# A change to a kernel

A Trainium2 kernel in raw Bass. Each change is traced through the code before it is run; then its result is given, and at the end why.

## The inputs

From the reference program:

~~~python
D_MODEL = 1024
BATCH = 1
SEQ = 256
DEPTH = 2
DEC_BATCH = 8
DEC_SEQ = 8
PAST_LEN = 1024
PAGE_SIZE = 128
N_MIXERS = 2
N_SWA_LAYERS = (DEPTH + 1) // 2
N_GLA_LAYERS = DEPTH // 2
SWA_HEAD_DIM = 64
SWA_HEADS = D_MODEL // SWA_HEAD_DIM
SWA_KV_HEADS = SWA_HEADS // 4
SWA_GROUP = SWA_HEADS // SWA_KV_HEADS
WINDOW = 128
SWA_BLOCK = 128
ROPE_THETA = 10000.0
GLA_HEADS = 4
GLA_KEY_DIM = D_MODEL // 2
GLA_VAL_DIM = D_MODEL
GLA_DK = GLA_KEY_DIM // GLA_HEADS
GLA_DV = GLA_VAL_DIM // GLA_HEADS
GLA_GATE_RANK = 16
GLA_GATE_NORMALIZER = 16.0
GLA_CHUNK = 64
N_EXPERTS = 64
TOP_K = 8
N_GROUPS = 8
TOPK_GROUPS = 4
EXPERT_FF = D_MODEL // 4
SHARED_FF = EXPERT_FF
ROUTED_SCALE = 2.5
MOE_BLOCK = 128
NORM_EPS = 1e-6
kernel_name = "hybrid_swa_gla_moe_adaln_step"
_drawn_inputs = setup_inputs
def setup_inputs(seed: int = 0) -> dict:
    key = jax.random.key(seed)
    ks = iter(jax.random.split(key, 40))
    f32 = jnp.float32
    def nrm(shape, scale):
        return jax.random.normal(next(ks), shape, f32) * scale
    D = D_MODEL
    qkv_w = (SWA_HEADS + 2 * SWA_KV_HEADS) * SWA_HEAD_DIM
    gla_in = 2 * GLA_KEY_DIM + 2 * GLA_VAL_DIM
    return {
        "x_prompt": nrm((BATCH, SEQ, D), 1.0),
        "x_sample": nrm((DEC_BATCH, DEC_SEQ, D), 1.0),
        "c_prompt": nrm((BATCH, D), 1.0),
        "c_sample": nrm((DEC_BATCH, D), 1.0),
        "cache_swa_k": nrm((N_SWA_LAYERS, DEC_BATCH, WINDOW, SWA_KV_HEADS, SWA_HEAD_DIM), 1.0),
        "cache_swa_v": nrm((N_SWA_LAYERS, DEC_BATCH, WINDOW, SWA_KV_HEADS, SWA_HEAD_DIM), 1.0),
        "state_gla": nrm((N_GLA_LAYERS, DEC_BATCH, GLA_HEADS, GLA_DK, GLA_DV), 0.5),
        "norm_mix_g": 1.0 + nrm((DEPTH, D), 0.05),
        "norm_ffn_g": 1.0 + nrm((DEPTH, D), 0.05),
        "final_g": 1.0 + nrm((D,), 0.05),
        "ada_w": nrm((DEPTH, D, 6 * D), 0.5 * D ** -0.5),
        "ada_b": nrm((DEPTH, 6 * D), 0.02),
        "swa_wqkv": nrm((N_SWA_LAYERS, D, qkv_w), D ** -0.5),
        "swa_sinks": nrm((N_SWA_LAYERS, SWA_HEADS), 0.5),
        "swa_wo": nrm((N_SWA_LAYERS, SWA_HEADS * SWA_HEAD_DIM, D), (SWA_HEADS * SWA_HEAD_DIM) ** -0.5),
        "gla_win": nrm((N_GLA_LAYERS, D, gla_in), D ** -0.5),
        "gla_wa1": nrm((N_GLA_LAYERS, D, GLA_GATE_RANK), D ** -0.5),
        "gla_wa2": nrm((N_GLA_LAYERS, GLA_GATE_RANK, GLA_KEY_DIM), GLA_GATE_RANK ** -0.5),
        "gla_ba": nrm((N_GLA_LAYERS, GLA_KEY_DIM), 0.1),
        "gla_norm_g": 1.0 + nrm((N_GLA_LAYERS, GLA_DV), 0.05),
        "gla_wo": nrm((N_GLA_LAYERS, GLA_VAL_DIM, D), GLA_VAL_DIM ** -0.5),
        "moe_router": nrm((DEPTH, D, N_EXPERTS), D ** -0.5),
        "moe_bias": nrm((DEPTH, N_EXPERTS), 0.01),
        "moe_wg": nrm((DEPTH, N_EXPERTS, D, EXPERT_FF), D ** -0.5),
        "moe_wu": nrm((DEPTH, N_EXPERTS, D, EXPERT_FF), D ** -0.5),
        "moe_wd": nrm((DEPTH, N_EXPERTS, EXPERT_FF, D), EXPERT_FF ** -0.5),
        "shared_wg": nrm((DEPTH, D, SHARED_FF), D ** -0.5),
        "shared_wu": nrm((DEPTH, D, SHARED_FF), D ** -0.5),
        "shared_wd": nrm((DEPTH, SHARED_FF, D), SHARED_FF ** -0.5),
    }
def setup_inputs(seed=0):
    import zlib
    import numpy as np
    out = dict(_drawn_inputs(seed))
    spreads = {}
    factors = {'swa_sinks': 7.515}
    for name, (base, spread) in spreads.items():
        noise = np.random.default_rng([zlib.crc32(name.encode()), seed]).standard_normal(out[name].shape)
        drawn = base * np.exp(spread * noise) if base else spread * noise
        out[name] = __import__('jax').numpy.asarray(drawn.astype(out[name].dtype))
    for name, factor in factors.items():
        out[name] = (out[name] * factor).astype(out[name].dtype)
    return out
~~~

## The kernel

This version passes the check below. Parts that the changes do not touch are left out, as marked.

~~~python
from contextlib import ExitStack
import concourse.bass as bass
import numpy as np
from concourse import mybir
F32 = mybir.dt.float32
F32R = mybir.dt.float32r
BF16 = mybir.dt.bfloat16
I32 = mybir.dt.int32
ALU = mybir.AluOpType
ACT = mybir.ActivationFunctionType
AX = mybir.AxisListType
P = 128
D = 1024
KC = D // P
SEQ = 256
DB, DT = 8, 8
NS = DB * DT
# ... lines 18 to 21 left out
HEADS, KVH, HD = 16, 4, 64
# ... lines 23 to 53 left out
PASSES = pass_plan()
NP = len(PASSES)
# ... lines 56 to 62 left out
CONSTS = dict(
    all=dict(ident=128, ones=128, slot=128, tie=64, token=448, part=6, ecol=1, keycol=1, keyrow=64, caprow=64, avg=128, fold=32, eps=1),
# ... lines 65 to 77 left out
def const_table():
# ... lines 79 to 88 left out
    put("eps", np.full((P, 1), EPS))
# ... lines 90 to 106 left out
    half = HD // 2
    inv = (np.float32(10000.0) ** (-np.arange(half, dtype=np.float32) / np.float32(half))).astype(np.float32)
# ... lines 109 to 133 left out
def laid_out(x):
# ... lines 135 to 154 left out
    out["shared_up"] = np.stack([blocks(np.concatenate([g, u], 1))[0] for g, u in zip(f["shared_wg"], f["shared_wu"])])
# ... lines 156 to 166 left out
class Flag:
# ... lines 168 to 173 left out
    def wait(self, eng, n=None):
        n = self.n if n is None else n
        if n > 0:
            eng.wait_ge(self.h, n)
def decoder_step(nc, a, debug=None):
    with ExitStack() as ctx:
        names = {}
        def sb(name, shape, dt=F32, c=ctx):
            names[name] = names.get(name, -1) + 1
            return c.enter_context(nc.sbuf_tensor(f"s_{name}_{names[name]}", shape, dt))
        def sem(name):
            return ctx.enter_context(nc.semaphore(name))
# ... lines 186 to 188 left out
        bank = [pair[i // 2][:, i % 2, :] for i in range(4)]
        ybank = ctx.enter_context(nc.psum_tensor("ybank", [P, 2, 512], F32))
        bank += [ybank[:, 0, :], ybank[:, 1, :]]
# ... lines 192 to 207 left out
        def cc(name):
            at, n = lay[name]
            part = next(p for p, (lo, hi) in const_range.items() if lo <= at < hi)
            lo = const_range[part][0]
            return csts[part][:, at - lo:at - lo + n]
# ... lines 213 to 219 left out
        ident, ones = cc("ident"), cc("ones")
# ... lines 221 to 253 left out
        spare = sb("spare", [P, 16])
        def squares(act, i):
            act.activation(spare[:, i:i + 1], cc("eps"), ACT.Sqrt)
# ... lines 257 to 262 left out
        def sums(pe, i, half, b):
            for m in range(4 * half, 4 * half + 4):
                pe.wait_ge(N["sq_full"], KC * i + m + 1)
                last = pe.matmul(b[32 * (m % 4):32 * (m % 4) + 32, 0:T], ones[:, 0:32], sq_of[i][:, m % 4, :], start=not half, stop=bool(half))
            last.then_inc(N["sum_psum"], 1)
        def mean(pe, i, b):
            pe.wait_ge(N["part_full"], i + 1)
            pe.matmul(b[:, 0:T], cc("avg"), part_of[i], start=True, stop=True).then_inc(N["mean_psum"], 1)
        def root(act, i, b):
            act.wait_ge(N["sum_psum"], 2 * i + 2)
# ... lines 273 to 278 stand in the diff
            dve.wait_ge(N["rstd_full"], i + 1)
        def scaled_dve(dve, i, scale, shift):
            s = sample_view(hT)
            dve.wait_ge(N["x_full"], KC * i)
            settled(dve, dve.tensor_tensor(s, sample_view(xT), bc_t(scale[:, :, 1:NC_]), ALU.mult))
# ... lines 284 to 306 left out
        def keep_awake(pe, b, n):
            for _ in range(n):
                pe.matmul(b[:, 0:P], ident, ones, start=True, stop=True)
        def ada_pair(i):
            return {1: (18, 19), 2: (20, 21), 3: (22, 23)}[i]
        def out_projection(i, slots, src, gate, scale, shift, ready):
            b_sum, seen = bank[2], {}
            @block.tensor
            def _(pe):
# ... lines 316 to 324 left out
                    who = item_used if m % 4 == 3 else proj_psum
                    seen[m] = (who.h, who.up(last))
                    if m == 5:
                        sums(pe, i, 0, b_sum)
                sums(pe, i, 1, b_sum)
# ... lines 330 to 343 stand in the diff
                for m in range(KC):
                    dve.wait_ge(*seen[m])
# ... lines 346 to 353 stand in the diff
        asb = []
        ADA_GROUPS = [(0, 1), (2, 3), (4, 5, 6), (7, 8, 9), (10, 11), (12, 13, 14), (15, 16, 17), (18, 19), (20, 21), (22, 23)]
        ADA_BANKS = [7, 5, 7, 6, 7, 7, 7, 5, 4, 5]
        group_of = {n: g for g, rounds in enumerate(ADA_GROUPS) for n in rounds}
        gain_after = [g for g, rounds in enumerate(ADA_GROUPS) if {3, 9, 15, 21} & set(rounds)]
        def ends_group(n):
            return n == ADA_GROUPS[group_of[n]][-1]
        def mod_at(n):
            g = group_of[n]
            return g + 1 + sum(x <= g for x in gain_after)
        def ada_bank(n):
            return bank[ADA_BANKS[group_of[n]]]
        def ada_part(pe, n):
# ... lines 367 to 370 left out
            if x == 0 and same:
                pe.wait_ge(A["mod_full"], mod_at(ADA_GROUPS[same[-1]][-1]))
# ... lines 373 to 379 left out
        def ada_copy(act, n):
            if ends_group(n):
                g = group_of[n]
                act.wait_ge(item_used.h, ada_used[n])
                act.copy(asb[g % 2][:, :], ada_bank(n)[:, :]).then_inc(A["copied"], 1)
        def ada_fold(pe, n):
            if ends_group(n):
                g = group_of[n]
                pe.wait_ge(A["copied"], g + 1)
                for j in range(4):
                    last = pe.matmul(ada_bank(n)[:, 32 * j:32 * j + 32], asb[g % 2][:, j * P:(j + 1) * P], cc("fold"), start=True, stop=True)
                last.then_inc(A["folded"], 1)
        def ada_mod(dve, n):
            if not ends_group(n):
                return
            g = group_of[n]
            rounds = ADA_GROUPS[g]
            (l, r), c = ROUNDS[rounds[0]], len(rounds)
            dve.wait_ge(A["folded"], g + 1)
            dve.tensor_tensor(mod[l][:, 4 * r:4 * (r + c), :].rearrange("p (x j) c -> p x j c", j=4),
                              ada_bank(n)[:, 0:P].rearrange("p (j n) -> p j n", n=32)[:, :, 0:NC_ * c].rearrange("p j (x c) -> p x j c", c=NC_),
                              vt1[:, 48 * l + 4 * r:48 * l + 4 * (r + c)].rearrange("p (x j) -> p x j", j=4).unsqueeze(3).to_broadcast([P, c, 4, NC_]),
                              ALU.add).then_inc(A["mod_full"], 1)
            if g in gain_after:
                first = any(ROUNDS[x][1] == 3 for x in rounds)
                sec, row = (1, V2_MIX + 8 * l) if first else (4, V2_FFN + 8 * l)
                s = mod[l][:, 8 * sec:8 * sec + 8, :]
                dve.wait_ge(A["mod_full"], mod_at(n) - 1)
                dve.scalar_tensor_tensor(s, s, 1.0, vt2[:, row:row + 8].unsqueeze(2).to_broadcast([P, KC, NC_]),
                                         ALU.add, ALU.mult).then_inc(A["mod_full"], 1)
                dve.wait_ge(A["mod_full"], mod_at(n))
        qkv_last = []
        def front():
# ... lines 413 to 416 left out
            with ExitStack() as c:
# ... lines 418 to 427 left out
                asb[:] = [sb(f"asb{i}", [P, 512], c=c) for i in range(2)]
# ... lines 429 to 494 left out
                def _(pe):
# ... lines 496 to 500 left out
                    for n in range(4):
                        ada_part(pe, n)
                        if n:
                            keep_awake(pe, bank[6], 5 if n == 2 else 3)
                        ada_fold(pe, n)
                    keep_awake(pe, bank[6], 5)
                    def ada_after(g):
                        if g > 1:
                            ada_fold(pe, 2 + g)
# ... lines 510 to 618 left out
                    for i in range(U + 3):
# ... lines 620 to 627 left out
                        if i - 1 in AT_SLOT:
                            ada_fold(pe, AT_SLOT[i - 1])
                        if i in (2, 3):
                            keep_awake(pe, bank[6], 5)
# ... lines 632 to 639 left out
                def _(act):
# ... lines 641 to 648 left out
                    for n in range(4):
                        ada_copy(act, n)
                    act.wait_ge(A["mod_full"], mod_at(3))
                    shifted_act(act, 0, mod[0][:, 8:16, :], mod[0][:, 0:8, :])
                    def token_out(g):
# ... lines 654 to 660 left out
                        for x in range(2 if g == 3 else 1):
# ... lines 662 to 668 left out
                            last = act.copy(o, i_)
# ... lines 670 to 673 left out
                    def turned_out(f):
# ... lines 675 to 678 left out
                        if part_ < 2 and t == 2:
                            last = act.copy(qs[:, :, part_, :, :].rearrange("p b g t -> p g b t"),
                                            b.rearrange("p (g x) -> p g x", x=P)[:, :, 0:NS].rearrange("p g (b t) -> p g b t", t=DT))
                        elif part_ < 2:
                            last = act.copy(qT[:, 4 * part_:4 * part_ + 4, t0:t0 + tn], b.rearrange("p (j t) -> p j t", t=P)[:, :, 0:tn])
                        else:
                            last = act.copy(kT[:, :, t0:t0 + tn], b.rearrange("p (j t) -> p j t", t=P)[:, 0:2, 0:tn])
                        last.then_inc(F["tr_out"], 1)
                    for g in range(6):
                        token_out(g)
                        if g:
                            ada_copy(act, 3 + g)
# ... lines 691 to 693 left out
                    ada_copy(act, 9)
# ... lines 695 to 697 left out
                    ada_copy(act, 10)
                    act.activation(spare[:, 8:9], cc("eps"), ACT.Exp)
                    for i in range(U + 3):
# ... lines 701 to 703 left out
                        if i < U:
# ... lines 705 to 707 left out
                            for h in range(nh):
                                last = act.activation(s[:, h, 0:nk + 1], s[:, h, 0:nk + 1], ACT.Exp, bias=q[:, 0, h:h + 1], accum_out=q[:, 1, h:h + 1])
                            last.then_inc(F["exp_full"], 1)
                        if 2 <= i < U + 2:
# ... lines 712 to 717 left out
                            if nh == 2:
                                j = nk // P
                                last = act.copy(pT[u % 2].rearrange("p (h j) t -> p h j t", h=2)[:, :, 0:j, :],
                                                b.rearrange("p (h j t) -> p h j t", h=2, t=P)[:, :, 0:j, :])
                            else:
                                act.copy(pT[u % 2][:, 0, :], b[:, 0:P])
                                last = act.copy(pT[u % 2][0:NS, 1, :], b[0:NS, P:2 * P])
                            last.then_inc(F["pT_full"], 1)
                        if i in AT_SLOT:
                            ada_copy(act, AT_SLOT[i])
                @block.vector
                def _(dve):
# ... lines 730 to 733 left out
                    for n in range(4):
                        ada_mod(dve, n)
# ... lines 736 to 739 left out
                    ada_mod(dve, 4)
                    ada_mod(dve, 5)
                    def rope(i, steps_=(0, 1, 2)):
# ... lines 743 to 752 left out
                        cos = cc("cos")[0:tn, 32 * t:32 * t + 32].unsqueeze(1).to_broadcast([tn, 20, 32])
                        sin = cc("sin")[0:tn, 32 * t:32 * t + 32].unsqueeze(1).to_broadcast([tn, 20, 32])
# ... lines 755 to 765 left out
                    ada_mod(dve, 6)
                    ada_mod(dve, 7)
# ... lines 768 to 770 left out
                    for n in (8, 9, 10):
                        ada_mod(dve, n)
                    dve.tensor_copy(upper_b[:, 0, :], cc("upper"))
                    dve.tensor_copy(upper_b[:, 1, :], cc("upper2"))
                    dve.tensor_copy(upper_b[:, 2, :], ones)
                    for i in range(U + 3):
                        if 2 <= i <= 4:
                            rope(2, (i - 2,))
                        if i < U:
# ... lines 780 to 784 left out
                            if kind == "prompt":
                                m = cc("mask1" if x else "mask0").unsqueeze(1).to_broadcast([P, 2, nk])
                                last = dve.scalar_tensor_tensor(s[:, :, 0:nk], bk[:, :, 0:nk], HD ** -0.5, m, ALU.mult, ALU.add)
                            else:
                                dve.scalar_tensor_tensor(s[:, 0, 0:P], bk[:, 0, 0:P], HD ** -0.5, cc("maskc"), ALU.mult, ALU.add)
                                last = dve.scalar_tensor_tensor(s[:, 0, P:P + NS], bk[:, 0, P:P + NS], HD ** -0.5,
                                                                cc("maskn")[:, 56 - DT * x:120 - DT * x], ALU.mult, ALU.add)
# ... lines 792 to 815 left out
                        if i - 1 in AT_SLOT:
                            ada_mod(dve, AT_SLOT[i - 1])
# ... lines 818 to 820 left out
        def gla():
            with ExitStack() as c:
# ... lines 823 to 854 left out
                asb[:] = [rs[:, 0, 512 * x:512 * x + 512] for x in range(2)]
# ... lines 856 to 862 left out
                def _(pool):
                    pool.wait_ge(S["acc_out"], 2)
# ... lines 865 to 910 left out
                def _(pe):
# ... lines 912 to 918 left out
                    pe.wait_ge(A["mod_full"], mod_at(21))
# ... lines 920 to 1034 left out
                def _(act):
                    act.wait_ge(G["a1_psum"], 1)
                    act.copy(a1T[:, :], bank[7][:, 0:T]).then_inc(G["a1_full"], 1)
# ... lines 1038 to 1041 left out
                    act.activation(b_[:, :, :], b_[:, :, :], ACT.Exp).then_inc(G["exp_full"], 1)
# ... lines 1043 to 1047 left out
                    def ke_exps(u):
# ... lines 1049 to 1053 left out
                        for x in range(2):
                            for i in range(4):
                                k0 = P * n + 64 * x
                                last = act.activation(ke[u % 2][:, x, i, 0:16 * (i + 1)], b_[:, h, k0:k0 + 16 * (i + 1)], ACT.Exp,
# ... lines 1058 to 1062 left out
                    act.activation(eb[:, :, :], b_[:, :, :], ACT.Exp)
                    act.activation(ks[:, :, :], b_[:, :, SEQ:T], ACT.Exp, scale=-1.0)
                    act.wait_ge(G["diff_full"], 1)
                    for x in (qe, kd[:, :, :, :], koff, qoff):
                        act.activation(x, x, ACT.Exp)
                    act.activation(kds[:, :, :], kds[:, :, :], ACT.Exp).then_inc(G["decay_full"], 1)
# ... lines 1069 to 1072 left out
                    for g in range(4):
                        for u in (2 * g, 2 * g + 1):
                            act.wait_ge(G["at_psum"], u + 1)
                            act.copy(kdt[:, u, :], bank[4 + u % 2][:, 0:P]).then_inc(G["kdt_full"], 1)
# ... lines 1077 to 1111 left out
                def _(dve):
# ... lines 1113 to 1119 left out
                    for h in range(GH):
                        dve.tensor_tensor_scan(b_[:, h, :], cc("reset"), g_[:, h, :], 0.0, ALU.mult, ALU.add).then_inc(G["b_full"], 1)
# ... lines 1122 to 1168 left out
                    tri = cc("tri")
# ... lines 1170 to 1181 left out
                    dve.tensor_tensor(ats[:, :, :], bank[6][0:NS, 0:GH * NS].rearrange("p (h t) -> p h t", h=GH),
                                      cc("tri8")[0:NS, :].unsqueeze(1).to_broadcast([NS, GH, NS]), ALU.mult).then_inc(G["samp_full"], 1)
                    def keys_by_row(i):
# ... lines 1185 to 1187 left out
                        dve.tensor_tensor(km2[0:NS, 512 * (i % 2):512 * (i % 2) + 512].rearrange("p (d n) -> p d n", d=4),
                                          bank[7][0:NS, h * P:(h + 1) * P].unsqueeze(1).to_broadcast([NS, 4, P]),
                                          cc("rowsel")[0:NS, 0:4].unsqueeze(2).to_broadcast([NS, 4, P]), ALU.mult)
# ... lines 1191 to 1264 left out
        SEMS = ("r_psum", "r_sig", "tok_psum", "tok_hi", "tok_lo", "sh_psum", "sh_silu", "sh_h", "topk_full",
                "cnt_psum", "pw_full", "pw_psum", "pwT_full", "perm_full", "sort_psum", "order_full", "h_kept",
                "sel_full", "fill_full", "fill_act", "fill_dve", "gu_full", "silu_full", "hh_full", "tr_full", "hT_full",
                "gt_full", "y_full", "y_high", "y_low", "acc_full", "acc_out", "acc_out2", "back_psum")
        S = {n: sem(n) for n in SEMS}
# ... lines 1270 to 1273 left out
        def expert_slots(l):
            for r in LOAD_ORDER:
# ... lines 1276 to 1283 left out
                last_item[s] = (S["gu_full"], l * NP + pass_of[r] + 1)
                last_dn[d] = (S["y_full"], 2 * (l * NP + pass_of[r] + 1))
# ... lines 1286 to 1302 left out
        def shared_stream(l):
            def gate_up(dst):
                return [(dst.rearrange("p k n -> p (k n)"), a["shared_up"][l])]
# ... lines 1306 to 1308 left out
        W0, W1, W2 = bank[7], bank[0], bank[1]
        acc = {(0, 0): bank[4], (0, 1): bank[5], (1, 0): bank[2], (1, 1): bank[3],
               (2, 0): bank[6][0:NS, :], (2, 1): bank[6][NS:P, :]}
        def moe(l):
            with ExitStack() as c:
# ... lines 1314 to 1327 left out
                with ExitStack() as c1:
                    tok32 = [sb(f"tok32_{t}", [P, D], c=c1) for t in range(2)] + [hbuf[:, KC * T:KC * T + D]]
                    slc, mm = (sb(n, [P, 3, NE], c=c1) for n in ("slc", "mm"))
                    mb2 = sb("mb2", [P, 3, 2, NE], BF16, c=c1)
                    t8 = sb("t8", [P, 24, 8], c=c1)
                    gs, gm, m8 = (sb(n, [P, 3, 8], c=c1) for n in ("gs", "gm", "m8"))
                    gr = sb("gr", [P, 3, 8], c=c1)
                    sm = sb("sm", [P, 3, 2], c=c1)
                    sigT = sb("sigT", [P, 2, P], c=c1)
                    pw = sb("pw", [P, 3, 2, NE], c=c1)
                    pwT = sb("pwT", [P, 3, P], c=c1)
# ... lines 1339 to 1344 stand in the diff
                        pool.dma_start(h_saved, hbuf[:, 0:KC * T]).then_inc(S["h_kept"], 16)
                        pool.wait_ge(S["order_full"], l + 1)
                        for t, (t0, tn) in enumerate(TILES):
                            pool.wait_ge(S["tok_hi"], 6 * l + 2 * t + 2)
                            if t == 2:
# ... lines 1350 to 1355 left out
                    def _(pe):
# ... lines 1357 to 1367 left out
                        def token_rows(n):
                            t, k4 = n // 2, n % 2
                            b = (W0, W1)[n % 2]
                            t0, tn = TILES[t]
                            if n >= 2:
                                pe.wait_ge(S["tok_hi"], 6 * l + n - 1)
                            for j in range(4):
# ... lines 1375 to 1397 stand in the diff
                        pe.matmul(W0[:, 192:256], ones_b, m1, start=False, stop=False)
                        pe.matmul(W0[:, 192:256], ones_b[0:NS, :], m2, start=False, stop=True)
                        for t, (t0, tn) in enumerate(TILES):
                            last = pe.matmul(W0[:, 256:258], mb2[0:tn, t, :, :].rearrange("p u e -> p (u e)"), ones_b[0:tn, 0:2], start=(t == 0), stop=(t == 2))
                        last.then_inc(S["cnt_psum"], 1)
                        pe.matmul(W1[:, 0:64], up, m0, start=True, stop=True)
                        pe.matmul(W1[:, 64:128], ones_b, m0, start=True, stop=False)
                        pe.matmul(W1[:, 64:128], up, m1, start=False, stop=True)
# ... lines 1406 to 1417 stand in the diff
                        last.then_inc(S["pw_psum"], 1)
                        shared_up(1, 0, range(KC))
                        pe.wait_ge(S["pwT_full"], l + 1)
                        for t in range(3):
                            for u in range(2):
# ... lines 1423 to 1428 stand in the diff
                    def _(act):
                        act.wait_ge(S["r_psum"], 3 * l + 1)
                        act.activation(sigT[:, 0, :], logit[:, 0:P], ACT.Sigmoid).then_inc(S["r_sig"], 1)
# ... lines 1432 to 1437 stand in the diff
                            hi = htok[:, t, 0, :] if t < 2 else htok2[0:NS, :]
                            src = b[0:tn, :].rearrange("p (a m) -> p m a", m=8)
                            act.wait_ge(S["tok_psum"], 6 * l + n + 1)
                            act.copy(tok32[t][0:tn, :].rearrange("p (m a) -> p m a", m=8)[:, :, 64 * k4:64 * k4 + 64], src)
                            act.copy(hi.rearrange("p (m a) -> p m a", m=8)[:, :, 64 * k4:64 * k4 + 64], src).then_inc(S["tok_hi"], 1)
                        act.wait_ge(S["sh_psum"], 2 * l + 1)
                        act.activation(ovh[:, 0, :], bank[2][:, 0:T], ACT.Silu).then_inc(S["sh_silu"], 1)
                        act.wait_ge(S["pw_psum"], l + 1)
                        act.copy(pwT[:, :, :], W1[:, 0:384].rearrange("p (t n) -> p t n", n=P)).then_inc(S["pwT_full"], 1)
                        act.wait_ge(S["sh_psum"], 2 * l + 2)
                        act.activation(ovh[:, 1, :], bank[4][:, 0:T], ACT.Silu).then_inc(S["sh_silu"], 1)
                    @block.vector
                    def _(dve):
# ... lines 1451 to 1481 left out
                        dve.scalar_tensor_tensor(keyr[:, :], W0[:, 192:256], 64.0, cc("keyrow"), ALU.mult, ALU.add)
                        dve.tensor_copy(cols[:, 2:3], W0[:, 256:257])
                        step(dve.scalar_tensor_tensor(cols[:, 0:1], W0[:, 256:257], 64.0, cc("keycol"), ALU.mult, ALU.add))
                        step(dve.tensor_scalar(over[:, :], keyr[:, :], cols[:, 0:1], None, ALU.is_gt))
                        step(dve.tensor_reduce(cols[:, 1:2], over[:, :], AX.X, ALU.add))
                        dve.tensor_scalar(perm[:, :], cc("token")[:, 0:NE], cols[:, 1:2], None, ALU.is_equal).then_inc(S["perm_full"], 1)
# ... lines 1488 to 1492 left out
                        dve.tensor_copy(order[0:1, :], W0[0:1, 384:448]).then_inc(S["order_full"], 1)
                        dve.wait_ge(S["order_full"], l + 1)
                        step(dve.reciprocal(sm[:, :, 1], sm[:, :, 0]))
                        dve.scalar_tensor_tensor(w_, w_, 2.5, sm[:, :, 1:2].to_broadcast([P, 3, NE]), ALU.mult, ALU.mult)
                        dve.wait_ge(S["cnt_psum"], 2 * l + 2)
                        dve.scalar_tensor_tensor(pw[:, :, 0, :], W1[:, 0:192].rearrange("p (t e) -> p t e", e=NE), -BIG, mb2[:, :, 0, :],
                                                 ALU.add, ALU.mult).then_inc(S["pw_full"], 1)
# ... lines 1500 to 1505 stand in the diff
                        pos_, w_ = (b[:, 0:192].rearrange("p (t e) -> p t e", t=3) for b in (W2, W1))
                        dve.tensor_copy(posS[:, :, :], pos_)
                        dve.tensor_copy(wpartS[:, :, :, 2:4], cc("part").rearrange("p (s u) -> p s u", u=2).unsqueeze(2).to_broadcast([P, 3, NE, 2]))
                        dve.tensor_copy(wpartS[NS:P, 2, :, 0:2], cc("part")[NS:P, 4:5].unsqueeze(2).to_broadcast([NS, NE, 2]))
                        dve.tensor_copy(wpartS[:, 0:2, :, 0], w_[:, 0:2, :])
# ... lines 1511 to 1513 left out
                        step(dve.tensor_tensor(wovS[:, :, :], posS[:, :, :], cc("caprow").unsqueeze(1).to_broadcast([P, 3, NE]), ALU.subtract))
# ... lines 1515 to 1519 left out
                yhi, ylo = (sb(n, [P, 2, 512], F32R, c=c2) for n in ("yhi", "ylo"))
# ... lines 1521 to 1557 left out
                def hT_at(p):
                    return l * (NP + 2 * NB) + 2 + p + 2 * sum(last_of(x) for x in range(p))
                shown = [(htok[:, 0, 0, :], 0), (htok[:, 0, 1, :], 0), (htok[:, 1, 0, :], 1), (htok[:, 1, 1, :], 1), (htok2[:, :], 2)]
                @block.tensor
                def _(pe):
# ... lines 1563 to 1571 left out
                    def slot_weights(q):
                        for j in range(BATCHES[q]):
                            ranks = [r for r, _ in PASSES[BATCH_START[q] + j]]
                            n4, at = 4 * len(ranks), 256 + 16 * j
                            for s in range(3):
                                last = pe.matmul(W0[:, at:at + n4].rearrange("p (e u) -> p e u", u=4), sel[:, s, P * j:P * j + P],
# ... lines 1578 to 1591 stand in the diff
                        return last
                    pe.wait_ge(S["tok_lo"], 3 * (l + 1))
                    for f in range(4):
                        pe.wait_ge(S["sel_full"], l * NB + 1)
                        if f >= 2:
# ... lines 1597 to 1601 left out
                    for t, (t0, tn) in enumerate(TILES):
                        for half in range(2):
                            for f in range(2):
                                last = pe.matmul(acc[(t, half)], ovh[:, f, t0:t0 + tn], shd[:, f, 512 * half:512 * half + 512],
                                                 start=(f == 0), stop=False)
                    item_used.up(pe.drain())
                    for p in range(NP):
                        if p == NP - 1:
# ... lines 1610 to 1620 left out
                        for k in range(KC):
                            for r, o, n in groups:
                                w = gu_ring[:, gu_of[(l, r)][0], :].rearrange("p (u k n) -> p k u n", u=2, n=FF)
                                last = pe.matmul(W0[o:o + n, :], tokens_of(p, k)[:, o:o + n], w[:, k, :, :],
# ... lines 1625 to 1627 left out
                        if fills:
                            if p:
                                pe.wait_ge(S["y_low"], 2 * (l * NP + p))
# ... lines 1631 to 1640 left out
                        pe.wait_ge(S["hh_full"], l * NP + p + 1)
                        for f in range(2):
                            last = pe.transpose(W0[:, f * P:(f + 1) * P], hh[:, f:FF:2], ident)
# ... lines 1644 to 1655 left out
                            pe.wait_ge(down_in[d].h, n)
                        for half in range(2):
                            for f in range(2):
                                for r, o, n in groups:
                                    w0 = D * f + 512 * half
# ... lines 1661 to 1671 stand in the diff
                        act.wait_ge(S["fill_full"], filled(q, f))
                        act.copy(fill_target(q, f), fill_source(q, f)).then_inc(S["fill_act"], 1)
                    def weights_out(q):
                        n = BATCHES[q]
                        return act.copy(wall[:, 0:n, :, :].rearrange("p j e u -> p (j e u)"), W0[:, 256:256 + 16 * n])
                    def slot_out(p):
                        names, j = [r for r, _ in PASSES[p]], BATCH_OF[p][1]
                        for r, o, n in column_groups(PASSES[p]):
                            w = wall[o:o + n, j, names.index(r), :]
                            act.activation(wsl[p % 2][o:o + n, 0:1], w[:, 0:1], ACT.Identity, bias=w[:, 1:2])
                            last = act.copy(wsl[p % 2][o:o + n, 1:2], w[:, 2:3])
# ... lines 1683 to 1686 left out
                    act.wait_ge(S["tr_full"], l * (NP + 1) + 1)
# ... lines 1688 to 1690 left out
                    for p in range(NP):
                        if p == NP - 1:
                            left = any_left(act)
                        q = BATCH_OF[p][0]
                        act.wait_ge(S["gu_full"], l * NP + p + 1)
                        act.activation(sg[:, :], W0[:, 0:FF], ACT.Silu).then_inc(S["silu_full"], 1)
                        for f in fills_in(p)[::2]:
                            fill_out(q + 1, f)
                        if p + 1 < NP and not last_of(p):
                            if p:
                                act.wait_ge(S["gt_full"], l * NP + p)
                            slot_out(p + 1)
                        act.wait_ge(S["tr_full"], l * (NP + 1) + p + 2)
                        act.copy(hTs[:, :, :], W0[:, 0:FF].rearrange("p (f s) -> p f s", s=P)).then_inc(S["hT_full"], 1)
                        if last_of(p):
                            weights_out(q + 1).then_inc(S["hT_full"], 1)
                            act.wait_ge(S["hT_full"], hT_at(p) + 2)
                            act.wait_ge(S["gt_full"], l * NP + p)
                            slot_out(p + 1).then_inc(S["hT_full"], 1)
                        for half in range(2):
                            act.wait_ge(S["y_full"], 2 * (l * NP + p) + half + 1)
                            act.copy(yhi[:, half, :], (W1, W2)[half]).then_inc(S["y_high"], 1)
                        for r in LOAD_ORDER[NDN:]:
                            d, _, used = dn_of[(l, r)]
                            if used[1] == 2 * (l * NP + p + 1):
# ... lines 1716 to 1718 left out
                    act.wait_ge(S["y_low"], 2 * (l + 1) * NP)
                    rest_act(act, left)
                @block.vector
                def _(dve):
                    def select(q):
                        for h in range(BATCHES[q]):
                            experts = PASSES[BATCH_START[q] + h]
                            caps = [cap for _, cap in experts]
                            if len(set(caps)) == 1:
                                n, cap, r0 = len(experts), caps[0], experts[0][0]
                                last = dve.tensor_tensor(sel[:, :, h * P:(h + 1) * P].rearrange("p t (e s) -> p t e s", s=cap),
                                                         cc("slot")[:, 0:cap].unsqueeze(1).unsqueeze(1).to_broadcast([P, 3, n, cap]),
                                                         posS[:, :, r0:r0 + n].unsqueeze(3).to_broadcast([P, 3, n, cap]), ALU.is_equal)
                            else:
                                for r, cap, o in places(experts):
                                    last = dve.tensor_tensor(sel[:, :, h * P + o:h * P + o + cap],
                                                             cc("slot")[:, 0:cap].unsqueeze(1).to_broadcast([P, 3, cap]),
# ... lines 1736 to 1747 left out
                    dve.wait_ge(S["tr_full"], l * (NP + 1) + 1)
                    select(1)
                    for p in range(NP):
                        if p == NP - 1:
                            left = any_left(dve)
                        q = BATCH_OF[p][0]
                        dve.wait_ge(S["silu_full"], l * NP + p + 1)
                        dve.wait_ge(S["hT_full"], hT_at(p))
                        dve.scalar_tensor_tensor(hh[:, :], sg[:, :], wsl[p % 2][:, 0:1], W0[:, FF:2 * FF], ALU.mult, ALU.mult).then_inc(S["hh_full"], 1)
                        for f in fills_in(p)[1::2]:
                            fill_out(q + 1, f)
                        for half in range(2):
                            dve.wait_ge(S["y_high"], 2 * (l * NP + p) + half + 1)
                            dve.tensor_tensor(ylo[:, half, :], (W1, W2)[half], yhi[:, half, :].bitcast(F32), ALU.subtract).then_inc(S["y_low"], 1)
                            if half == 0:
                                dve.tensor_scalar(gt[:, :], cc("token"), wsl[p % 2][:, 1:2], None, ALU.is_equal).then_inc(S["gt_full"], 1)
                        if last_of(p) and q + 2 < NB:
                            select(q + 2)
                    rest_dve(dve, left)
# ... lines 1767 to 1780 stand in the diff
                gate, i = mod[l][:, 40:48, :], 2 * (l + 1)
                if l == 0:
                    ada_gap(2)
                    next_norm(c, l, i, acct, gate, mod[1][:, 8:16, :], mod[1][:, 0:8, :])
                else:
                    final(c, l, i, acct, gate)
        def back(pe, l, i, acct, b, m, lag):
            if m == KC // 2:
                pe.wait_ge(S["acc_out2"], 2 * (l + 1))
            if m >= lag:
                pe.wait_ge(N["x_full"], KC * (i - 1) + m - lag + 1)
            for t, (t0, tn) in enumerate(TILES):
                last = pe.transpose(b[:, t0:t0 + tn], acct[0:tn, t, m * P:(m + 1) * P], ident[0:tn, 0:tn])
            last.then_inc(S["back_psum"], 1)
        def next_norm(c, l, i, acct, gate, scale, shift):
            sq_of[i] = sb("sq", [P, 4, T], c=c)
            part_of[i] = sb("part", [P, T], c=c)[:, :]
            asb[:] = [sb(f"asb{x}", [P, 512], c=c) for x in range(2)]
            turn = (W0, W1, W2)
            @block.tensor
            def _(pe):
                pe.wait_ge(S["acc_out"], 2 * (l + 1))
                for m in range(KC):
                    back(pe, l, i, acct, turn[m % 3], m, 3)
# ... lines 1805 to 1808 left out
                for n in ada_pair(i):
                    ada_part(pe, n)
                for n in ada_pair(i):
                    ada_fold(pe, n)
                keep_awake(pe, W0, 10)
            @block.scalar
            def _(act):
                squares(act, i)
                root(act, i, bank[2])
                for n in ada_pair(i):
                    ada_copy(act, n)
                shifted_act(act, i, scale, shift)
            @block.vector
            def _(dve):
# ... lines 1823 to 1826 left out
                for n in ada_pair(i):
                    ada_mod(dve, n)
        def final(c, l, i, acct, gate):
# ... lines 1830 to 1837 left out
            out = [ybank, pair[1], pair[0]]
# ... lines 1839 to 1841 left out
            def _(pe):
# ... lines 1843 to 1847 left out
                pe.wait_ge(S["acc_out"], 2 * (l + 1))
                for m in range(KC):
                    back(pe, l, i, acct, turn[m % 2], m, 2)
# ... lines 1851 to 1854 left out
            def _(act):
                act.activation(spare[:, i:i + 1], cc("eps"), ACT.Sqrt)
                for half in range(2):
                    act.wait_ge(E["x_psum"], 4 * (half + 1))
                    for t, (t0, tn) in enumerate(TILES):
                        n = 3 * half + t
                        if n >= 2:
                            act.wait_ge(N["sq_full"], KC * i + n - 1)
                        act.activation(junk[0:tn, n % 2, :], out[t][0:tn, half, :], ACT.Square,
                                       accum_out=stt[0:tn, half, t:t + 1]).then_inc(N["sq_full"], 1)
                act.wait_ge(N["part_full"], i + 1)
                act.activation(stt[:, 3, :], stt[:, 2, :], ACT.Sqrt, scale=1.0 / D, bias=cc("eps")).then_inc(N["root_full"], 1)
# ... lines 1867 to 1901 left out
        def rest(l, dn_ring, wovS, dg, ovh):
# ... lines 1903 to 1908 left out
            def any_left(eng):
                eng.wait_ge(S["gt_full"], l * NP + 1)
                return eng.value_load(excess[0:1, 0:1], min_val=0, max_val=T) > 0
            def rest_act(act, left):
                act.wait_ge(S["y_full"], 2 * (l + 1) * NP)
# ... lines 1914 to 1924 left out
            def rest_dve(dve, left):
                with dve.If(left):
                    with dve.Fori(0, NE) as it:
# ... lines 1928 to 1931 left out
                        for f in range(2):
                            dve.wait_ge(silu_in, it * 2 + (f + 1))
                            dve.tensor_tensor(ovh[:, f, :], ovh[:, f, :], W2[:, 0:T], ALU.mult).then_inc(h_in, 1)
                            dve.wait_ge(h_in, it * 4 + (2 * f + 1))
                            dve.tensor_tensor(ovh[:, f, :], ovh[:, f, :], W0[:, 0:T], ALU.mult).then_inc(h_in, 1)
# ... lines 1937 to 1942 stand in the diff
                        for t, (t0, tn) in enumerate(TILES):
                            last = pe.matmul(W0[:, t0:t0 + tn], ones[0:tn, :], dg[0:tn, t0:t0 + tn], start=True, stop=True)
                        last.then_inc(rows, 1)
                        pe.wait_ge(w_in, it * 32 + 32)
                        for f in range(2):
# ... lines 1948 to 1955 left out
                        for t, (t0, tn) in enumerate(TILES):
                            for half in range(2):
                                for f in range(2):
                                    last = pe.matmul(acc[(t, half)], ovh[:, f, t0:t0 + tn], dw[:, f, 512 * half:512 * half + 512],
# ... lines 1960 to 1973 left out
        def ada_gap(i):
            for n in ada_pair(i):
# ... lines 1976 to 1978 left out
        def front_streams():
# ... lines 1980 to 1990 left out
            for half in range(2):
                wo_slots.append(stream_next(weights(a["wo"][half])))
# ... lines 1993 to 2000 left out
        for half in range(2):
            gwo_slots.append(stream_next(weights(a["gwo"][half])))
# ... lines 2003 to 2026 left out
~~~

## The check

Each version is built for the chip and then run in the instruction-level simulator with its race detector on. The run must end, and the outputs must be finite and agree with the reference within bounds. A version can fail by a data race, a semaphore race, a deadlock, NaN or inf, wrong values, a read of memory that it has not written, or a refusal by the build. The simulator fills memory that was never written with NaN and refuses most reads of bytes that still belong to an earlier tile.

## Change 1, to the kernel above

~~~diff
--- before.py
+++ after.py
@@ -273,6 +273,8 @@
             act.copy(part_of[i], b[:, 0:T]).then_inc(N["part_full"], 1)
             act.wait_ge(N["mean_psum"], i + 1)
             act.activation(rstd[:, :], b[:, 0:T], ACT.Sqrt, bias=cc("eps")).then_inc(N["root_full"], 1)
+            if i:
+                act.activation(spare[:, 4 + i:5 + i], cc("eps"), ACT.Sigmoid if i % 2 else ACT.Exp)
         def reciprocal_root(dve, i):
             dve.wait_ge(N["root_full"], i + 1)
             dve.reciprocal(rstd[:, :], rstd[:, :]).then_inc(N["rstd_full"], 1)
@@ -330,14 +332,10 @@
                 mean(pe, i, b_sum)
                 for n in ada_pair(i):
                     ada_part(pe, n)
-                for n in ada_pair(i):
-                    ada_fold(pe, n)
             @block.scalar
             def _(act):
                 squares(act, i)
                 root(act, i, b_sum)
-                for n in ada_pair(i):
-                    ada_copy(act, n)
                 shifted_act(act, i, scale, shift)
             @block.vector
             def _(dve):
@@ -346,8 +344,6 @@
                     gated_add(dve, m, bank[m % 2], gate)
                 ready(dve)
                 scaled_dve(dve, i, scale, shift)
-                for n in ada_pair(i):
-                    ada_mod(dve, n)
         A = {n: sem("ada_" + n) for n in ("copied", "folded", "mod_full")}
         ada_slots, ada_in, ada_used = [], [], []
         ROUNDS = [(l, r) for l in range(2) for r in range(12)]
@@ -1339,6 +1335,7 @@
                     keyr, over, perm = (sb(n, [P, NE], c=c1) for n in ("keyr", "over", "perm"))
                     cols = sb("cols", [P, 8], c=c1)
                     ones_b = upper_b[:, 2, :]
+                    asb[:] = [None, sb("asb_moe", [P, 512], c=c1)]
                     @block.gpsimd
                     def _(pool):
                         normed(pool, 2 * l + 1)
@@ -1375,23 +1372,29 @@
                                 last = pe.transpose(b[0:tn, j * P:(j + 1) * P], hT[:, 4 * k4 + j, t0:t0 + tn], ident)
                             last.then_inc(S["tok_psum"], 1)
                         token_rows(0)
+                        token_rows(1)
                         pe.wait_ge(S["r_sig"], 2 * l + 1)
                         pe.transpose(W2[:, 0:64], sigT[0:64, 0, :], ident[0:64, 0:64])
                         pe.transpose(R1, sigT[64:P, 0, :], ident[64:P, 64:P])
                         pe.wait_ge(S["r_sig"], 2 * l + 2)
                         pe.transpose(W2[:, 64:128], sigT[0:64, 1, :], ident[0:64, 0:64]).then_inc(S["r_psum"], 1)
-                        for n in range(1, 6):
-                            token_rows(n)
                         def shared_up(f, u, ks):
                             for k in ks:
                                 last = pe.matmul(bank[2 + 2 * f + u][:, 0:T], shw[:, k, FF * u + P * f:FF * u + P * f + P], hT[:, k, :],
                                                  start=(k == 0), stop=(k == KC - 1))
                             return last
                         slot_in[sg_].wait(pe, sg_n)
-                        shared_up(0, 0, range(4))
+                        shared_up(0, 0, range(2))
+                        for n in range(2, 6):
+                            token_rows(n)
+                            if n == 2:
+                                for x in ada_pair(2 * l + 1):
+                                    ada_fold(pe, x)
+                            if n < 5:
+                                shared_up(0, 0, (n,))
+                        shared_up(0, 0, (5,))
                         pe.wait_ge(S["tok_hi"], 6 * l + 6)
                         pe.wait_ge(S["topk_full"], l + 1)
-                        pe.wait_ge(A["mod_full"], mod_at(19 + 4 * l))
                         up, up2 = upper_b[:, 0, :], upper_b[:, 1, :]
                         m0, m1, m2 = mb2[:, 0, 0, :], mb2[:, 1, 0, :], mb2[0:NS, 2, 0, :]
                         pe.matmul(W0[:, 192:256], ones_b, m0, start=True, stop=False)
@@ -1406,12 +1409,12 @@
                         pe.matmul(W1[:, 128:192], ones_b, m0, start=True, stop=False)
                         pe.matmul(W1[:, 128:192], ones_b, m1, start=False, stop=False)
                         pe.matmul(W1[:, 128:192], up2[0:NS, :], m2, start=False, stop=True).then_inc(S["cnt_psum"], 1)
-                        shared_up(0, 0, range(4, 6))
+                        shared_up(0, 0, range(6, KC))
+                        shared_up(0, 1, (0,))
                         pe.wait_ge(S["perm_full"], l + 1)
                         pe.matmul(W0[0:1, 384:448], cc("ecol")[0:NE, :], perm[0:NE, :], start=True, stop=True)
                         pe.matmul(W0[0:1, 448:512], cols[0:NE, 2:3], perm[0:NE, :], start=True, stop=True).then_inc(S["sort_psum"], 1)
-                        shared_up(0, 0, range(6, KC))
-                        shared_up(0, 1, range(KC)).then_inc(S["sh_psum"], 1)
+                        shared_up(0, 1, range(1, KC)).then_inc(S["sh_psum"], 1)
                         pe.wait_ge(S["pw_full"], l + 1)
                         for t in range(3):
                             last = pe.transpose(W1[:, t * P:(t + 1) * P], pw[:, t, :, :].rearrange("p u e -> p (u e)"), ident)
@@ -1423,6 +1426,7 @@
                                 last = pe.matmul((W2, W1)[u][:, 64 * t:64 * t + 64], pwT[64 * u:64 * u + 64, t, :],
                                                  perm[64 * u:64 * u + 64, :], start=True, stop=True)
                         last.then_inc(S["sort_psum"], 1)
+                        pe.wait_ge(A["mod_full"], mod_at(19 + 4 * l))
                         shared_up(1, 1, range(KC)).then_inc(S["sh_psum"], 1)
                         item_used.up(pe.drain())
                     @block.scalar
@@ -1432,6 +1436,8 @@
                         act.wait_ge(S["r_psum"], 3 * l + 2)
                         act.activation(sigT[0:NE, 1, :].rearrange("p (u t) -> p u t", u=2), logit2.unsqueeze(1).to_broadcast([NE, 2, NS]),
                                        ACT.Sigmoid).then_inc(S["r_sig"], 1)
+                        for x in ada_pair(2 * l + 1):
+                            ada_copy(act, x)
                         for n, (t, k4) in enumerate((t, k4) for t in range(3) for k4 in range(2)):
                             b = (W0, W1)[n % 2]
                             tn = TILES[t][1]
@@ -1500,6 +1506,8 @@
                         step(dve.tensor_tensor(over[0:1, :], W0[0:1, 448:512], cc("caprow")[0:1, :], ALU.subtract))
                         step(dve.tensor_reduce(cols[0:1, 3:4], over[0:1, :], AX.X, ALU.max))
                         dve.tensor_scalar(excess[0:1, 0:1], cols[0:1, 3:4], 0.0, None, ALU.max)
+                        for x in ada_pair(2 * l + 1):
+                            ada_mod(dve, x)
                         dve.wait_ge(S["sh_silu"], 2 * l + 1)
                         dve.tensor_tensor(ovh[:, 0, :], ovh[:, 0, :], bank[3][:, 0:T], ALU.mult).then_inc(S["sh_h"], 1)
                         dve.wait_ge(S["sort_psum"], 2 * l + 2)
@@ -1578,14 +1586,18 @@
                                                  wpartS[:, s, ranks[0]:ranks[-1] + 1:ranks[1] - ranks[0], :], start=(s == 0), stop=(s == 2))
                         return last
                     def combine(p):
-                        pe.wait_ge(S["y_low"], 2 * (l * NP + p + 1))
+                        pe.wait_ge(S["y_high"], 2 * (l * NP + p + 1))
                         pe.wait_ge(S["gt_full"], l * NP + p + 1)
                         g = gt
                         for y in (yhi, ylo):
+                            if y is ylo:
+                                pe.wait_ge(S["y_low"], 2 * (l * NP + p + 1))
                             for t in range(2):
                                 for half in range(2):
-                                    pe.matmul(acc[(t, half)], g[:, t * P:(t + 1) * P], y[:, half, :], start=False,
+                                    last = pe.matmul(acc[(t, half)], g[:, t * P:(t + 1) * P], y[:, half, :], start=False,
                                               stop=(p == NP - 1 and y is ylo))
+                            if p == NP - 1 and y is ylo:
+                                last.then_inc(S["acc_full"], 1)
                             for half in range(2):
                                 last = pe.matmul(bank[6][:, :], g[:, 320 - 64 * half:448 - 64 * half], y[:, half, :], start=False,
                                                  stop=(p == NP - 1 and y is ylo and half == 1))
@@ -1661,11 +1673,10 @@
                                     last = pe.matmul((W1, W2)[half][o:o + n, :], hTs[:, f, o:o + n],
                                                      dn_ring[:, dn_of[(l, r)][0], w0:w0 + 512], start=(f == 0), stop=(f == 1))
                             last.then_inc(S["y_full"], 1)
-                    keep_awake(pe, W0, 10)
-                    pe.wait_ge(S["y_low"], 2 * (l + 1) * NP)
                     rest_pe(pe, left)
+                    keep_awake(pe, W0, 3)
                     combine(NP - 1).then_inc(S["acc_full"], 1)
-                    keep_awake(pe, W0, 8)
+                    keep_awake(pe, W0, 4)
                 @block.scalar
                 def _(act):
                     def fill_out(q, f):
@@ -1767,14 +1778,15 @@
                 acct = hbuf[:, 0:3 * D].rearrange("p (t d) -> p t d", d=D)
                 @block.scalar
                 def _(act):
-                    act.wait_ge(S["acc_full"], l + 1)
-                    act.copy(acct[0:NS, 2, 0:512], bank[6][0:NS, :])
-                    act.copy(acct[0:NS, 2, 512:1024], bank[6][NS:P, :])
-                    act.copy(acct[:, 0, 0:512], ybank[:, 0, :]).then_inc(S["acc_out"], 1)
-                    act.copy(acct[:, 0, 512:1024], ybank[:, 1, :]).then_inc(S["acc_out2"], 1)
+                    act.wait_ge(S["acc_full"], 2 * l + 1)
+                    act.copy(acct[:, 0, 0:512], ybank[:, 0, :])
+                    act.wait_ge(S["acc_full"], 2 * l + 2)
+                    act.copy(acct[0:NS, 2, 0:512], bank[6][0:NS, :]).then_inc(S["acc_out"], 1)
+                    act.copy(acct[:, 0, 512:1024], ybank[:, 1, :])
+                    act.copy(acct[0:NS, 2, 512:1024], bank[6][NS:P, :]).then_inc(S["acc_out2"], 1)
                 @block.vector
                 def _(dve):
-                    dve.wait_ge(S["acc_full"], l + 1)
+                    dve.wait_ge(S["acc_full"], 2 * l + 1)
                     dve.tensor_copy(acct[:, 1, 0:512], pair[1][:, 0, :]).then_inc(S["acc_out"], 1)
                     dve.tensor_copy(acct[:, 1, 512:1024], pair[1][:, 1, :]).then_inc(S["acc_out2"], 1)
                 c2.close()
@@ -1937,6 +1949,7 @@
                         dve.wait_ge(sums_in, it + 1)
             def rest_pe(pe, left):
                 with pe.If(left):
+                    pe.wait_ge(S["y_low"], 2 * (l + 1) * NP)
                     pe.wait_ge(h_back, 16 * KC)
                     with pe.Fori(0, NE) as it:
                         pe.wait_ge(dg_in, it + 1)
~~~

### Trace

1. Hunks in order.
- `root`: for `i` > 0, a one-column activation into `spare[:, 4+i]`.
- `out_projection`: `ada_fold`, `ada_copy`, `ada_mod` leave; `ada_part` stays.
- `moe` c1: `asb[:] = [None, asb_moe]`, 2 KiB.
- PE in `moe`: `token_rows(1)` (W1) earlier; `shared_up(0,0)` (bank 2) cut into pieces; the fold enters at n == 2; `shared_up(0,1,(0,))` (bank 3) before the `perm_full` wait; the `mod_full` wait moves before `shared_up(1,1)` (bank 5).
- ACT and DVE in `moe`: `ada_copy` after `r_sig`; `ada_mod` before the first `sh_silu` wait.
- `combine`: `y_high` before the yhi half, `y_low` before ylo, an extra `acc_full`.
- Tail of PE: fewer `keep_awake`, and the `y_low` wait goes inside `rest_pe`.
- Epilogue: ACT copies reordered around two `acc_full` values; `acc_out` and `acc_out2` cover other copies.

2. `spare` columns. For i = 1, 2, 3 they are 5, 6, 7. `squares` writes column i, the front writes column 8, and the width is 16. The input is `cc("eps")`, a [P, 1] SBUF constant already used as a bias. No printed line reads `spare`.

3. Which `asb` does the moved group use? `ada_pair(1)` = (18, 19) is group 7, and `ada_pair(3)` = (22, 23) is group 9. Both give `g % 2` = 1, so `asb[1]` is used and `None` is never touched. `ada_copy` writes all 512 columns before `copied` reaches g+1, and `ada_fold` waits for that. `next_norm` reassigns both entries before group 8 needs `asb[0]`. The growth of c1 is 2 KiB.

4. Is bank 5 free for the whole delay? `ADA_BANKS[7]` and `[9]` are 5. In `moe`, bank 5 is next written by `shared_up(1,1)`, bank 2+2+1. In front of it stands `pe.wait_ge(A["mod_full"], mod_at(19 + 4 * l))`. For l=0 that is 7+1+3 = 11; for l=1, 9+1+4 = 14. Groups 7 and 9 are not in `gain_after` ([1, 3, 6, 8]), so `ada_mod` increments once and the numbers match.

5. Cycle of waits? PE reaches the fold after `token_rows(2)`, which needs `tok_hi` 6l+1. ACT gives that after `ada_copy`, whose `item_used` count comes from an `ada_part` far earlier on PE. DVE reaches `ada_mod` after `sort_psum` 2l+1, which PE issues before the `mod_full` wait. PE then gets `mod_full` from a DVE instruction that waits only for `folded`. There is no cycle.

6. Does the new mod value reach its users? Group 9 fills the gate 40:48 of `mod[1]`. PE's `mod_full` wait precedes the second `sh_psum`, ACT waits for that, and the later stages hang from it. The user in `final` is therefore ordered.

7. `shared_up(0,0)` pieces: range(2), then n = 2, 3, 4, then 5, then 6 and 7. Each k occurs once, start at 0 and stop at 7. The matmuls between go to W0, W1, W2 and bank 5, so the flags of bank 2 are untouched. Bank 3 takes k = 0, then 1 to 7. Whether `logit` lies in W1 or `R1` in bank 3 is in left-out lines; these stay undecided.

8. `combine`. The yhi half reads what ACT finished under `y_high` 2(lNP+p+1); ylo waits for `y_low`. DVE's reading of yhi beside PE's reading is harmless. After a pass, W1 and W2 are rewritten only once PE has passed a `y_low` wait for it, and the untaken or taken `rest_pe` has its own wait. `keep_awake` on W0 follows the `hT_full` handshake.

9. `acc_full` counts. At p = NP-1 the ylo loop over t, half increments once, and the returned bank 6 matmul increments once: 2 per layer. The waits 2l+1 and 2l+2 fit. At 2l+1, banks 4, 5, 2, 3 are complete, and ACT copies only `ybank[:, 0, :]` while DVE takes `pair[1]`; bank 6 is still being written but not read.

10. What does `acc_out` promise now? Formerly both bank 6 copies and `ybank[:, 0, :]` preceded it. Now ACT increments it on `act.copy(acct[0:NS, 2, 0:512], bank[6][0:NS, :])`; two later copies remain, `ybank[:, 1, :]` and `bank[6][NS:P, :]`, and only the last raises `acc_out2`. For the SBUF side, `back` at m = 0..3 reads columns 0:512 of all three tiles, all covered. From m = 4 it waits `acc_out2` ≥ 2(l+1). That side is right.

11. Who writes bank 6 after `acc_out` alone? In `next_norm` (l=0), `turn = (W0, W1, W2)` is banks 7, 0, 1; the sums use bank 2, the ada group uses bank 4 (already copied). Bank 6 is not touched by printed lines there.

12. In `final` (l=1), `out = [ybank, pair[1], pair[0]]` occupies banks 4, 5, 2, 3, 0, 1, both halves. `back(pe, l, i, acct, turn[m % 2], m, 2)` rotates over two banks. The definition of `turn` is left out, but banks 7 and 6 are the only two outside `out`; W0, W1 would put a scratch bank in the sample output `pair[0]`.

13. With bank 6 in `turn`, the first trips run: `acc_out` ≥ 4 passes; m=0 and m=1 have m < lag, so no `x_full` wait, and m < 4, so no `acc_out2` wait. One of these two trips transposes into `bank[6][:, 0:T]` on 128 partitions. ACT meanwhile still has a 512-column copy of bank 5 and then `bank[6][NS:P, :]` to read. Nothing printed orders this write after that read. The Trainium skill's PSUM page says engines on one bank and quadrant must be separated by semaphore, and that a collision corrupts data. Before the change, `acc_out` covered both bank 6 reads, which closed exactly this.

14. Could a hidden line close it? An `acc_out2` wait in `final` before m = 1 would, and the printed wait just before the loop is on `acc_out`. For m ≥ 2 the `x_full` wait does not help m = 0 or 1.

15. Weighing. Counts, folding slot and bank 5 hold. The weakened `acc_out` leaves ACT's late read of bank 6's upper half against PE's early transpose in `final`, resting on the inferred `turn`. The forecast is a PSUM race there.

Verdict before the run: it fails with a data race (chance of passing: 35 in 100).

### Result

The version failed with a data race.

~~~text
PsumBankConflict: PSUM bank conflict (core 0): PE WRITE(bank6) and the earlier Activation READ(bank6) both use PSUM bank 6, partitions 64-95, and nothing orders them: the earlier instruction is Activation instruction #1126 and engine PE is only synchronized with Activation instructions through #1124.
Prior Instruction I-14560 : ACT TensorCopy out=[dt.float32@s_hbuf_0_set+2560:[[4096, 64], [1, 512]]] in=[dt.float32@bank6_set+32768:[[512, 64], [1, 512]]]  update:S[acc_out2]++1
Current Instruction I-14577 :  PE Matmult out=[dt.float32@bank6_set:[[512, 128], [1, 128]]] in=[dt.float32@s_cst_0_set:[[1193, 128], [1, 128]], dt.float32@s_hbuf_0_set+128:[[4096, 128], [1, 128]]] start_tensor_calc=True stop_tensor_calc=True is_transpose=True tile_size=(128, 128) tile_position=(0, 0) 
~~~

## Trying a fix

Step 13 found it: Activation #1126, I-14560, is the `bank[6][NS:P, :]` copy that raises `acc_out2`; PE, ordered only through #1124, the `acc_out` copy, issues I-14577, the m = 1 transpose. `acc_out` must cover both bank 6 reads; swapping two ACT copies supplies that.

~~~diff
--- before.py
+++ after.py
@@ -1782,7 +1782,7 @@
                     act.copy(acct[:, 0, 0:512], ybank[:, 0, :])
                     act.wait_ge(S["acc_full"], 2 * l + 2)
-                    act.copy(acct[0:NS, 2, 0:512], bank[6][0:NS, :]).then_inc(S["acc_out"], 1)
-                    act.copy(acct[:, 0, 512:1024], ybank[:, 1, :])
-                    act.copy(acct[0:NS, 2, 512:1024], bank[6][NS:P, :]).then_inc(S["acc_out2"], 1)
+                    act.copy(acct[0:NS, 2, 0:512], bank[6][0:NS, :])
+                    act.copy(acct[0:NS, 2, 512:1024], bank[6][NS:P, :]).then_inc(S["acc_out"], 1)
+                    act.copy(acct[:, 0, 512:1024], ybank[:, 1, :]).then_inc(S["acc_out2"], 1)
                 @block.vector
                 def _(dve):
~~~

The last bank 6 read now raises `acc_out`, which PE awaits before the loop with `back`. The bank 5 read raises `acc_out2`, awaited before m = 4. Both semaphores again cover the copies they covered before the change; their counts, the early `ybank[:, 0, :]` copy and the space stay the same. What remains is a second fault later in `final`, in left-out lines, which the stop hid; the rest of the run up to there was clean, so passing is likely. Chance of passing: 91 in 100.

The patched version passed the check.

The pass confirms that the swap orders both bank 6 reads before PE's transposes; the patched version was not run on a chip. It cures the fault and keeps the early `ybank[:, 0, :]` copy. It gives up PE's start beside the upper bank 6 read, in layer 0 too. "`acc_out` must cover both" is too strong: an `acc_out2` wait before m = 1 in `final` would also serve. The second fault that the try allowed for did not appear. The pass covers the hunks together; none was run alone.

## Why change 1 failed

When one engine reads a PSUM bank and another engine later writes the same bank and quadrant, the write must be ordered after that read, by a semaphore wait or a chain of such waits. By the Trainium skill's PSUM page, a TensorE write and a ScalarE read overlapping in one bank and quadrant raise `PSUM_COLLISION` and mostly corrupt the read. Before the change, `acc_out` stood behind both bank 6 copies and protected them. A run on a chip can go wrong when the two overlap; this version was not run on one.

The trace in hindsight. The forecast was right, and for the right cause; steps 10 to 13 decided it. One clause of step 8 is false: the new `y_low` wait stands inside `with pe.If(left):`, so an untaken `rest_pe` waits for nothing, and on that path the `y_low` wait in `combine(NP - 1)` before its ylo half does the ordering. One clause of step 7 is false too: between the pieces of bank 2 the printed matmuls and transposes write only W0, W1 and bank 5, since the W2 transposes come before the first piece and the W2 matmuls after the last. Neither slip touched the verdict. Step 12 inferred bank 6 from `out`, since the `turn` of `final` is left out; the message confirms it at m = 1. Step 14's doubt about a hidden wait is settled by the message as well. Recounted, `mod_at(19)` = 11, `mod_at(23)` = 14 and two `acc_full` increments per layer hold. Step 7 left `logit` and `R1` open; the patched version's pass shows no simulator fault there.

To carry over. When PSUM evacuation copies are reordered around two semaphores, list for each bank which semaphore now covers its last read, and compare that with the first later write to the bank, even where the SBUF destinations are all correctly awaited.
